# A change to a kernel

A Trainium2 kernel in raw Bass. Each change is traced through the code before it is run; then its result is given, and at the end why.

## The inputs

From the reference program:

~~~python
D_MODEL = 1024
BATCH = 1
SEQ = 256
DEPTH = 2
D_MIX = D_MODEL
MLA_HEADS = 8
NOPE_DIM = 64
ROPE_DIM = 32
V_DIM = 64
QK_DIM = NOPE_DIM + ROPE_DIM
Q_RANK = 256
KV_RANK = 128
MLA_WIDTH = MLA_HEADS * V_DIM
LRU_WIDTH = D_MIX - MLA_WIDTH
LRU_BLOCKS = 8
LRU_BLOCK = LRU_WIDTH // LRU_BLOCKS
CONV_WIDTH = 4
LRU_C = 8.0
IN_SPLITS = (Q_RANK, Q_RANK + KV_RANK, Q_RANK + KV_RANK + ROPE_DIM,
             Q_RANK + KV_RANK + ROPE_DIM + LRU_WIDTH)
IN_COLS = Q_RANK + KV_RANK + ROPE_DIM + 2 * LRU_WIDTH
D_FF = 2816
N_EXPERTS = 8
TOP_K = 2
D_FF_EXPERT = 3584
N_DENSE = (DEPTH + 1) // 2
N_MOE = DEPTH // 2
ROPE_THETA = 10000.0
Q_BLOCK = 128
EPS = 1e-6
kernel_name = "hymba_mla_rglru_moe_adaln_trunk"
~~~

The reference program's inputs, by name, type and shape:

~~~text
x: float32 [1, 256, 1024]
c: float32 [1, 1024]
positions: int32 [1, 256]
w_ada: float32 [2, 2, 1024, 3072]
b_ada: float32 [2, 2, 3072]
norm_gain: float32 [2, 2, 1024]
w_in: float32 [2, 1024, 1440]
latent_gain: float32 [2, 384]
w_q_up: float32 [2, 256, 768]
w_kv_up: float32 [2, 128, 1024]
q_gain: float32 [2, 96]
k_gain: float32 [2, 96]
conv_w: float32 [2, 4, 512]
conv_b: float32 [2, 512]
w_a: float32 [2, 8, 64, 64]
b_a: float32 [2, 512]
w_x: float32 [2, 8, 64, 64]
b_x: float32 [2, 512]
lru_lambda: float32 [2, 512]
out_gain: float32 [2, 1024]
w_out: float32 [2, 1024, 1024]
ffn_w_gate: float32 [1, 1024, 2816]
ffn_w_up: float32 [1, 1024, 2816]
ffn_w_down: float32 [1, 2816, 1024]
router_w: float32 [1, 1024, 8]
moe_w_gate: float32 [1, 8, 1024, 3584]
moe_w_up: float32 [1, 8, 1024, 3584]
moe_w_down: float32 [1, 8, 3584, 1024]
~~~

## The kernel

This version passes the check below. Parts that the changes do not touch are left out, as marked.

~~~python
from contextlib import ExitStack
import numpy as np
import concourse.bass as bass
from concourse import mybir
from concourse.alu_op_type import AluOpType as ALU
F32 = mybir.dt.float32
F32R = mybir.dt.float32r
I32 = mybir.dt.int32
U32 = mybir.dt.uint32
ACT = mybir.ActivationFunctionType
AX = mybir.AxisListType.X
P = 128
# ... lines 13 to 17 left out
EFT = 4
SLOTS = 7
SPLITS = 3
# ... lines 21 to 25 left out
def trunk(nc, x_in, c_in, pos_in, w_ada, b_ada, norm_gain, w_in, latent_gain, w_q_up, w_kv_up, q_gain, k_gain,
          conv_w, conv_b, w_a, b_a, w_x, b_x, lru_lambda, out_gain, w_out, ffn_gate, ffn_up, ffn_down,
          router_w, moe_gate, moe_up, moe_down, out):
    _, SEQ, D = x_in.shape
# ... lines 30 to 42 left out
    NE = router_w.shape[2]
    D_FFE = moe_gate.shape[3]
    LAT = Q_RANK + KV_RANK + ROPE
    NT = SEQ // P
    KD = D // P
# ... lines 48 to 50 left out
    EW = EFT * P
    ECHUNKS = D_FFE // EW
# ... lines 53 to 56 left out
    with ExitStack() as ctx:
        def sb(name, cols, dt=F32):
            return ctx.enter_context(nc.sbuf_tensor(name, [P, cols], dt))
# ... lines 60 to 64 left out
        def sem(name):
            if name not in sems:
                sems[name] = ctx.enter_context(nc.semaphore(name))
            return sems[name]
        ps = ctx.enter_context(nc.psum_tensor("ps", [P, 8, 512], F32))
        PIECE = KD * EW
        HALFP = PIECE // 2
        arena = sb("arena", SLOTS * PIECE)
        CELL = 3 * D
        CELLS = SLOTS * PIECE // CELL
        WORK0 = 3
        work = arena[:, WORK0 * CELL:CELLS * CELL]
        x = sb("x", NT * D)[:, :].rearrange("p (t d) -> p t d", t=NT)
        hT, hTr = (v[:, :].rearrange("p (k n) -> p k n", k=KD) for v in two_views("hT", KD * SEQ))
        F, Fr = two_views("F", 3724)
        ident = sb("ident", P)
        ones = sb("ones", P)
        zero = sb("zero", 2)
        iota = sb("iota", SEQ)
        colA = sb("colA", 126)
        colB = sb("colB", 96)
        adav = sb("adav", 4 * 24)[:, :].rearrange("p (a n) -> p a n", a=4)
        adaA = sb("adaA", 4 * KD)[:, :].rearrange("p (a n) -> p a n", a=4)
        cact = sb("cact", KD)
        hb = sb("hb", 16)
        m2ls = sb("m2ls", 2 * LT)
        st = sb("st", 48)
        rs = sb("rs", 48)
        mx = sb("mx", 2 * H)
        den = sb("den", 2 * H)
# ... lines 95 to 101 stand in the diff
        tokens, tokensr = two_views("tokens", 3 * D)
        def part(buf, at, *dims):
            n = int(np.prod(dims))
            v = buf[:, at:at + n]
            if len(dims) == 1:
                return v
            names = "abcd"[:len(dims)]
            return v.rearrange(f"p ({' '.join(names)}) -> p {' '.join(names)}",
                               **{k: d for k, d in zip(names[1:], dims[1:])})
        xn = part(F, 0, NT, D)
        gr = part(F, 0, LT, SEQ)
        cT = part(F, 1024, 3, SEQ)
        xp = part(F, 1792, LT, SEQ + TAPS - 1)
        mask = part(F, 2828, SEQ)
        gains = part(F, 3084, 4, QK)
        cs = part(F, 3468, NT, 2, HALF)
        rw = part(F, 3532, KD, NE)
        tri = part(F, 3596, P)
# ... lines 120 to 144 left out
        f_tg = part(F, 0, FT * SEQ)
        f_hid = part(F, FT * SEQ, FT * SEQ)
        hh = part(tokensr, 0, KD, SEQ)
        hl = hTr
        fh = part(tokensr, KD * SEQ, 2, FT * SEQ)
        fl = part(Fr, 2 * FT * SEQ, 2, FT * SEQ)
        hTh = part(tokensr, 0, KD, P)
        hTl = part(tokensr, KD * P, KD, P)
        fTh = part(tokensr, 2 * KD * P, EFT, P)
        fTl = part(tokensr, (2 * KD + EFT) * P, EFT, P)
        hnat = part(F, 0, NT, D)
        e_tg = part(F, 2048, EW)
        e_hid = part(F, 2560, EW)
        sel = part(F, 3072, NT, P)
        swT = part(F, 3328, NT * P)
        ynat = hT[:, 0:KD // 2, :].rearrange("p k n -> p (k n)")
        gate_cols = ynat.rearrange("p (k n) -> p k n", k=KD)
        gate_row = hT[:, KD // 2:KD, :].rearrange("p k n -> p (k n)")
        pos_i = sb("pos_i", NT, I32)
        pos_f = sb("pos_f", NT)
# ... lines 165 to 168 left out
        SPLIT0, TOKENS = CELLS, CELLS + 2 * SPLITS * HALFP // CELL
        def place(cell, cols):
            if cell < CELLS:
                return arena[:, cell * CELL:cell * CELL + cols]
            if cell < TOKENS:
                return split[:, (cell - SPLIT0) * CELL:(cell - SPLIT0) * CELL + cols]
# ... lines 175 to 178 left out
        units.append(("d", CHUNKS - 1))
        fills = [("ada", 0, k, c, []) for k, c in enumerate((0, 1, 2, 4, 5, 6, 7, 8))]
        fills += [("win", 0, i, SPLIT0 + i, []) for i in range(4)]
# ... lines 182 to 204 stand in the diff
            ("wout", 1, 1, 10, []),
            ("wout", 1, 2, 11, []),
        ]
        pieces = [("g", 0), ("u", 0)]
        for c in range(1, ECHUNKS):
            pieces += [("g", c), ("u", c), ("d", c - 1)]
        pieces.append(("d", ECHUNKS - 1))
        NP = len(pieces)
        HP = 2 * NP
        assert NP % SLOTS == 0 and HP % SPLITS == 0
        for i in range(SLOTS):
            fills.append(("moe", 0, i, None, {0: [("z_done", 2)], 2: [("rg_ps", 2)], 3: [("wout_done", 2)]}.get(i, [])))
        n_dma = {"ada": 1, "win": 1, "wout": 1, "small": 6}
        landed, total = {}, {}
        for kind, a, i, cell, _ in fills:
            if kind in n_dma:
                total[cell] = total.get(cell, 0) + 16 * n_dma[kind]
                landed[kind, a, i] = (cell, total[cell])
        def fill_sem(cell):
            return sem("small_in" if cell is None else f"place{cell}_in")
        def wait_fill(eng, kind, a, i):
            cell, value = landed[kind, a, i]
            eng.wait_ge(fill_sem(cell), value)
            return cell
# ... lines 229 to 248 stand in the diff
                at = piece_slot(i) * PIECE
                es = bass.ds(e, 1)
                if kind == "d":
                    src = moe_down[0, es, c * EW:(c + 1) * EW, :].rearrange("e (f p) n -> p (e f) n", p=P)
                    dst = part(arena, at, EFT, D)
                else:
                    w = moe_gate if kind == "g" else moe_up
# ... lines 256 to 262 stand in the diff
                    piece(i, 0)
                    continue
                if kind == "ffn":
                    f = slice(i * FW, (i + 1) * FW)
                    for u, src, dims in (("g", ffn_gate[0][:, f].rearrange("(k p) f -> p k f", p=P), (KD, FW)),
                                         ("u", ffn_up[0][:, f].rearrange("(k p) f -> p k f", p=P), (KD, FW)),
                                         ("d", ffn_down[0][f, :].rearrange("(f p) n -> p f n", p=P), (FT, D))):
                        sp.dma_start(part(unit(u, i), 0, *dims), src).then_inc(sem(f"ffn_{u}{i % 3}_in"), 16)
                    continue
                s = fill_sem(cell)
                if kind == "ada":
                    sp.dma_start(place(cell, 3 * D), w_ada[a // 2, a % 2, i * P:(i + 1) * P, :]).then_inc(s, 16)
                elif kind == "win":
                    sp.dma_start(part(place(cell, 2 * IN_COLS), 0, 2, IN_COLS),
                                 w_in[a, i * 2 * P:(i + 1) * 2 * P, :].rearrange("(k p) n -> p k n", p=P))\
                        .then_inc(s, 16)
                elif kind == "wout":
                    n = min(3, KD - 3 * i)
                    sp.dma_start(part(place(cell, n * D), 0, n, D),
                                 w_out[a, i * 3 * P:(i * 3 + n) * P, :].rearrange("(k p) n -> p k n", p=P))\
                        .then_inc(s, 16)
                else:
                    sp.dma_start(wq, w_q_up[a].rearrange("(k p) n -> p k n", p=P)).then_inc(s, 16)
                    sp.dma_start(wkv, w_kv_up[a]).then_inc(s, 16)
                    for g, w in enumerate((w_a, w_x)):
                        pair = w[a].rearrange("(i two) r c -> two r i c", two=2)
                        for two in range(2):
                            r = slice(64 * two, 64 * two + 64)
# ... lines 291 to 304 stand in the diff
        @block.gpsimd
        def _(pool):
            g = nc.gpsimd
            g.memset(ident[:, :], 0.0).then_inc(sem("g0"), 1)
            g.memset(ones[:, :], 1.0).then_inc(sem("g0"), 1)
            g.memset(zero[:, :], 0.0).then_inc(sem("g0"), 1)
            g.memset(tri, 1.0).then_inc(sem("g0"), 1)
            g.memset(mask, 0.0).then_inc(sem("g0"), 1)
            for i, f in enumerate(inv_freq):
                g.memset(ivf[:, i:i + 1], f).then_inc(sem("g0"), 1)
            pool.wait_ge(sem("g0"), 5 + HALF)
            g.affine_select(out=ident[:, :], in_=ident[:, :], compare_op=ALU.not_equal, fill=1.0, base=0,
# ... lines 317 to 321 left out
            g.iota(iota[:, :], pattern=[[1, SEQ]], base=0, channel_multiplier=0,
                   allow_small_or_imprecise_dtypes=True).then_inc(sem("consts"), 1)
            def ada(a):
                for k in range(KD):
                    w = place(wait_fill(pool, "ada", a, k), 3 * D)
                    n = (a - 1) * KD + k
                    if k == 0:
                        g.tensor_scalar(w, w, cact[:, 0:1], 0.0, ALU.mult, ALU.add).then_inc(sem("ada_step1"), 1)
                    else:
                        g.tensor_scalar(w, w, cact[:, k:k + 1], 0.0, ALU.mult, ALU.add).then_inc(sem("g_prod"), 1)
                        pool.wait_ge(sem("g_prod"), n - a + 1)
                        g.tensor_tensor(w, w, prev, ALU.add).then_inc(sem("ada_step1"), 1)
                    pool.wait_ge(sem("ada_step1"), n + 1)
# ... lines 335 to 354 left out
        def _(pe):
            mm = nc.tensor.matmul
            tr = nc.tensor.transpose
            def ada_reduce(a):
                if a == 0:
                    pe.wait_ge(sem("ada_step0"), KD)
                else:
                    pe.wait_ge(sem("ada_step1"), KD * a)
# ... lines 363 to 365 left out
                last.then_inc(sem("ada_red"), 1)
# ... lines 367 to 383 left out
            def mixer(l):
# ... lines 385 to 388 left out
                parts = [part(place(wait_fill(pe, "win", l, i), 2 * IN_COLS), 0, 2, IN_COLS) for i in range(4)]
                def win(k, a, b):
# ... lines 391 to 404 left out
                last.then_inc(sem("z_done"), 1)
# ... lines 406 to 482 left out
                parts = [part(place(wait_fill(pe, "wout", l, i), 3 * D), 0, 3, D) for i in range(3)]
# ... lines 484 to 488 left out
                last.then_inc(sem("wout_done"), 1)
# ... lines 490 to 493 left out
            def dense():
                norm_transposes(1)
                def triple(out_, w, xh, xl, first, last_):
                    h, lo = (s[:, w[0], w[1]:w[1] + P] for s in (wh, wl))
                    mm(out_, h, xh, start=first, stop=False, skip_group_check=True)
                    mm(out_, h, xl, start=False, stop=False, skip_group_check=True)
                    return mm(out_, lo, xh, start=False, stop=last_, skip_group_check=True)
# ... lines 501 to 525 left out
            def experts():
# ... lines 527 to 530 left out
                for t in range(NT):
                    for k in range(KD):
                        last = mm(ps[:, 4, t * NE:(t + 1) * NE], hT[:, k, t * P:(t + 1) * P], rw[:, k, :],
                                  start=(k == 0), stop=(k == KD - 1))
                last.then_inc(sem("lg_ps"), 1)
                for t in range(NT):
                    for j in range(KD):
                        last = tr(ps[:, 2 * t + j // 4, (j % 4) * P:(j % 4 + 1) * P], hT[:, j, t * P:(t + 1) * P],
                                  ident[:, :])
                last.then_inc(sem("hnat_ps"), 1)
                pe.wait_ge(sem("chosen"), 1)
                mm(ps[:, 5, 0:NE], tri, rs[:, 0:NE], start=True, stop=True)
                mm(ps[:, 5, NE:2 * NE], ones[:, :], rs[:, 0:NE], start=True, stop=False)
                mm(ps[:, 5, NE:2 * NE], tri, rs[:, NE:2 * NE], start=False, stop=True)
                mm(ps[:, 6, 0:NE], ones[:, :], rs[:, 0:NE], start=True, stop=False)
                mm(ps[:, 6, 0:NE], ones[:, :], rs[:, NE:2 * NE], start=False, stop=True).then_inc(sem("rank_ps"), 1)
                pe.wait_ge(sem("hnat"), 2)
                pe.wait_ge(sem("meta"), 1)
                pe.wait_ge(sem("gate_cols"), 1)
                for j in range(KD):
                    last = mm(ps[:, 6 + j // 4, (j % 4) * P:(j % 4 + 1) * P], gate_cols[:, j, :], ident[:, :],
# ... lines 552 to 578 stand in the diff
                    mm(out_, xh, h, start=first, stop=False, skip_group_check=True)
                    mm(out_, xh, lo, start=False, stop=False, skip_group_check=True)
                    return mm(out_, xl, h, start=False, stop=last_, skip_group_check=True)
                for j in range(HP):
                    kind, c = pieces[j // 2]
# ... lines 584 to 589 stand in the diff
                    if kind == "d":
                        for f in range(EFT // 2):
                            ff = half * EFT // 2 + f
                            for n in range(2):
                                last = triple(ps[:, 4 + n, :], fTh[:, ff, :], fTl[:, ff, :],
                                              (j % SPLITS, f * D + n * 512), 512, c == 0 and ff == 0,
                                              c == ECHUNKS - 1 and ff == EFT - 1)
                    else:
                        for k in range(KD // 2):
                            kk = half * KD // 2 + k
# ... lines 600 to 618 stand in the diff
            tr(ps[:, 0, 0:126], rowsA[0:126, :], ident[0:126, 0:126])
            tr(ps[:, 0, P:P + 96], rowsB[0:96, :], ident[0:96, 0:96]).then_inc(sem("cols_ps"), 1)
            pe.wait_ge(sem("cols_in"), 1)
# ... lines 622 to 628 left out
        def _(act):
            A = nc.scalar.activation
            r = rowsA
            s = sem("rowsA_in")
# ... lines 633 to 648 left out
            A(cact[:, :], colA[:, C0:C0 + KD], ACT.Tanh, scale=0.5).then_inc(sem("a_set"), 1)
            A(m2ls[:, :], colA[:, LM:LM + 8], ACT.Abs).then_inc(sem("a_set"), 1)
            act.wait_ge(sem("a_set"), 2)
            A(m2ls[:, :], m2ls[:, :], ACT.Exp, scale=-1.0).then_inc(sem("a_set"), 1)
            act.wait_ge(sem("ang"), 1)
            A(cs.rearrange("p t i n -> p i t n"), ang, ACT.Sin).then_inc(sem("cs"), 1)
            roots = [0]
            def root(n):
                roots[0] += 1
                act.wait_ge(sem("ms"), roots[0])
                A(rs[:, 0:n], st[:, 0:n], ACT.Sqrt).then_inc(sem("root"), 1)
            def norm(n, meanwhile=None):
# ... lines 661 to 664 left out
                for t in range(NT):
                    A(xn[:, t, :], x[:, t, :], ACT.Square, accum_out=st[:, t:t + 1]).then_inc(sem("ss_n"), 1)
# ... lines 667 to 680 left out
            def mixer(l):
# ... lines 682 to 690 left out
                A(xp[:, :, TAPS - 1:], bank2(6).rearrange("p (i n) -> p i n", i=LT), ACT.Copy).then_inc(sem("xp"), 1)
                act.wait_ge(sem("rec_ps"), 2 * l + 2)
                A(gr, bank2(0).rearrange("p (i n) -> p i n", i=LT), ACT.Copy).then_inc(sem("rec_sb"), 1)
                act.wait_ge(sem("rec_sb"), l + 1)
                A(lq, gr, ACT.Square).then_inc(sem("g_sq"), 1)
# ... lines 696 to 716 left out
                A(lq, lq, ACT.Tanh, scale=GELU_B).then_inc(sem("g_tanh"), 1)
# ... lines 718 to 741 left out
                A(PT[:, 1, :, :].rearrange("p h n -> p (h n)"), bank2(2), ACT.Copy).then_inc(sem("pT_a"), 1)
                act.wait_ge(sem("pT_ps"), 2 * l + 2)
                A(PT[:, 0, :, :].rearrange("p h n -> p (h n)"), bank2(0), ACT.Copy).then_inc(sem("pT_a"), 1)
                act.wait_ge(sem("lq_free"), l + 1)
                A(lq, la, ACT.Sqrt).then_inc(sem("lroot"), 1)
                act.wait_ge(sem("rec"), l + 1)
                A(la, lx, ACT.Square).then_inc(sem("recsq"), 1)
                act.wait_ge(sem("o_sb"), l + 1)
                for t in range(NT):
                    last = A(PT[:, t, 0:H // 2, :].rearrange("p h n -> p (h n)"),
# ... lines 752 to 756 left out
                A(rbc, rbc, ACT.Sqrt).then_inc(sem("rbc_root"), 1)
                act.wait_ge(sem("onT_ps"), l + 1)
                for i in range(2):
                    last = A(mT[:, i, :], ps[:, 0, i * SEQ:(i + 1) * SEQ], ACT.Copy,
                             scale=colA[:, OG + 8 * l + i:OG + 8 * l + i + 1])
                last.then_inc(sem("mT_a"), 1)
                act.wait_ge(sem("wout_done"), l + 1)
                gate_evac(2 * l)
            def dense():
                def high(n):
                    kind, c = units[n]
# ... lines 768 to 778 stand in the diff
                        .then_inc(sem("hh"), 1)
                for n, (kind, c) in enumerate(units):
                    if kind == "u":
                        act.wait_ge(sem("f_wused"), n + 1)
                        A(f_tg, ps[:, 2 * (c % 2), :], ACT.Tanh, scale=0.5).then_inc(sem("f_tanh"), 1)
                        act.wait_ge(sem("f_hid"), c + 1)
                        A(fh[:, c % 2, :], f_hid, ACT.Copy).then_inc(sem("fh"), 1)
                    if n + SPLITS < len(units):
                        high(n + SPLITS)
                act.wait_ge(sem("f_wused"), len(units))
                gate_evac(1)
            def experts():
                norm(3)
                act.wait_ge(sem("hnat_ps"), 1)
                A(hnat[:, 0, :], bank2(0), ACT.Copy).then_inc(sem("hnat"), 1)
# ... lines 794 to 818 stand in the diff
                        A(e_tg, ps[:, 2 * (c % 2), :], ACT.Tanh, scale=0.5).then_inc(sem("e_tanh"), 1)
                    if j in turn_after:
# ... lines 821 to 828 stand in the diff
                    dense()
                else:
                    experts()
        @block.vector
        def _(dve):
            v = nc.vector
            chain = [0]
            def link(ins):
                chain[0] += 1
                ins.then_inc(sem("dve"), 1)
                dve.wait_ge(sem("dve"), chain[0])
# ... lines 840 to 855 left out
            for i in range(KD):
                w = place(wait_fill(dve, "ada", 0, i), 3 * D)
# ... lines 858 to 901 left out
            def norm(n, meanwhile=None):
# ... lines 903 to 909 left out
                for a in ((0,), (1,), (2, 3), ())[n]:
                    dve.wait_ge(sem("ada_red"), a + 1)
# ... lines 912 to 948 left out
            def mixer(l):
# ... lines 950 to 1047 left out
                v.tensor_copy(PT[:, 2, :, :].rearrange("p h n -> p (h n)"), bank2(4)).then_inc(sem("pT_d"), 1)
# ... lines 1049 to 1083 left out
                dve.wait_ge(sem("mT_a"), l + 1)
                v.tensor_copy(mark[:, 9:10], cact[:, 0:1]).then_inc(sem("mT"), 1)
                dve.wait_ge(sem("wout_done"), l + 1)
                residual(2 * l)
# ... lines 1088 to 1093 stand in the diff
                dve.wait_ge(sem("hT_dve"), 2)
                for half in range(2):
                    hs = slice(4 * half, 4 * half + 4)
                    dve.wait_ge(sem("hh"), half + 1)
                    v.tensor_tensor(hl[:, hs, :], hT[:, hs, :], hh[:, hs, :].bitcast(F32), ALU.subtract)\
                        .then_inc(sem("hl"), 1)
                low(1)
                low(2)
                for n, (kind, c) in enumerate(units):
                    if kind == "u":
# ... lines 1104 to 1110 left out
                        v.tensor_tensor(fl[:, c % 2, :], f_hid, fh[:, c % 2, :].bitcast(F32), ALU.subtract)\
# ... lines 1112 to 1116 left out
            def experts():
# ... lines 1118 to 1138 left out
                v.tensor_copy(hnat[:, 1, :], bank2(2)).then_inc(sem("hnat"), 1)
# ... lines 1140 to 1143 left out
                for t in range(NT):
                    one = part(F, 2584 + 64 * t, 2, 8)
                    link(v.tensor_scalar(one[:, 1, :], one[:, 1, :], st[:, 8 + t:9 + t], None, ALU.mult))
                    link(v.scalar_tensor_tensor(out=wts[:, t, :], in0=one[:, 0, :], scalar=st[:, 10 + t:11 + t],
                                                in1=one[:, 1, :], op0=ALU.mult, op1=ALU.add))
                dve.wait_ge(sem("rank_ps"), 1)
                pm = posm.rearrange("p t e -> p (t e)")
                link(v.scalar_tensor_tensor(out=pm, in0=ps[:, 5, 0:NT * NE], scalar=1.0, in1=rs[:, 0:NT * NE],
                                            op0=ALU.add, op1=ALU.mult))
                link(v.tensor_scalar(pm, pm, -1.0, None, ALU.add))
                cnt = part(F, 2700, NE)
                tmp = part(F, 2708, NE)
                inc = part(F, 2716, NE)
                per = part(F, 2724, NE)
                link(v.tensor_copy(cnt, ps[:, 6, 0:NE]))
# ... lines 1159 to 1217 stand in the diff
                        b = 2 * (c % 2)
                        v.scalar_tensor_tensor(out=e_tg, in0=e_tg, scalar=1.0, in1=ps[:, b, :], op0=ALU.add,
                                               op1=ALU.mult).then_inc(sem("e_mid"), 1)
                        dve.wait_ge(sem("e_mid"), p * ECHUNKS + c + 1)
                        v.scalar_tensor_tensor(out=e_hid, in0=e_tg, scalar=0.5, in1=ps[:, b + 1, :], op0=ALU.mult,
                                               op1=ALU.mult).then_inc(sem("e_hid"), 1)
                    if j in turn_after:
                        c = turn_after[j]
                        dve.wait_ge(sem("fT_hi"), p * ECHUNKS + c + 1)
# ... lines 1227 to 1242 stand in the diff
                    dense()
                else:
                    experts()
# ... lines 1246 to 1248 left out
def kernel(**inputs):
# ... lines 1250 to 1253 left out
    for name in _INS:
        a = np.ascontiguousarray(inputs[name])
        arrays[f"in_{name}"] = a
        args.append(nc.dram_tensor(f"in_{name}", a.shape, mybir.dt.from_np(a.dtype), kind="ExternalInput").ap())
    shape = arrays["in_x"].shape
    args.append(nc.dram_tensor("out_x", shape, F32, kind="ExternalOutput").ap())
# ... lines 1260 to 1262 left out
~~~

## The check

Each version is built for the chip and then run in the instruction-level simulator with its race detector on. The run must end, and the outputs must be finite and agree with the reference within bounds. A version can fail by a data race, a semaphore race, a deadlock, NaN or inf, wrong values, a read of memory that it has not written, or a refusal by the build. The simulator fills memory that was never written with NaN and refuses most reads of bytes that still belong to an earlier tile. The race detector takes semaphore waits and drains, with what follows from them, as order. Queue order serves between TensorE's matmuls and transposes, except in the row-tile case below; on another engine it does not order a compute instruction's write after an earlier compute instruction's read, whatever the distance. It also counts as data races, when nothing orders them, two engines on one PSUM bank and 32-partition quadrant, reads included; two matmuls from different row tiles of one tiling mode into one bank and quadrant; and two Pool instructions in which different Q7 cores both read or both write the same 16 partitions, the cores being counted from each operand's start partition. A wait on an engine's compute instruction covers its earlier compute instructions. Most reads of SBUF or PSUM bytes last written under another tensor's name are refused, padding included.

## Change 1, to the kernel above

~~~diff
--- before.py
+++ after.py
@@ -95,7 +95,7 @@
         mark = sb("mark", 16)
         posm = sb("posm", NT * NE)[:, :].rearrange("p (t e) -> p t e", t=NT)
         wts = sb("wts", NT * NE)[:, :].rearrange("p (t e) -> p t e", t=NT)
-        meta = sb("meta", 2 * 2 * NE + 1, I32)
+        meta = sb("meta", 2 * (2 * NE + 1) + 1, I32)
         split, splitr = two_views("split", 2 * SPLITS * HALFP)
         wh = splitr[:, 0:SPLITS * HALFP].rearrange("p (s n) -> p s n", s=SPLITS)
         wl = splitr[:, SPLITS * HALFP:].rearrange("p (s n) -> p s n", s=SPLITS)
@@ -182,23 +182,23 @@
         fills += [("small", 0, 0, None, [("wbd_zero", 1)])]
         fills += [("ada", 1, k, c, w) for k, (c, w) in enumerate((
             (TOKENS, []), (0, [("ada_step0", 2)]), (1, [("ada_step0", 3)]), (2, [("ada_step0", 4)]),
-            (TOKENS, [("ada_step1", 2)]), (0, [("ada_step1", 3)]), (9, [("z_done", 1)]), (12, [("z_done", 1)])))]
-        fills += [("wout", 0, 0, 1, [("ada_step1", 4)]), ("wout", 0, 1, 2, [("ada_step1", 5)]),
-                  ("wout", 0, 2, 0, [("ada_step1", 7)])]
-        ada2 = [("ada", 2, k, c, w) for k, (c, w) in enumerate((
-            (11, [("z_done", 1)]), (10, [("z_done", 1)]), (TOKENS, [("ada_step1", 6)]), (0, [("wout_done", 1)]),
-            (1, [("ada_red", 2)]), (2, [("wout_done", 1)]), (0, [("ada_step1", 13)]), (1, [("ada_step1", 14)])))]
-        ada3 = [("ada", 3, k, (2, 0)[k % 2], [("ada_step1", 15 + k if k < 2 else 16 + k)]) for k in range(KD)]
+            (0, [("ada_step1", 3)]), (1, [("ada_step1", 4)]), (2, [("ada_step1", 5)]), (0, [("ada_step1", 6)])))]
+        fills += [("wout", 0, i, SPLIT0 + i, [("z_done", 1)]) for i in range(3)]
+        fills += [("ada", 2, k, c, w) for k, (c, w) in enumerate((
+            (1, [("ada_step1", 7)]), (2, [("ada_step1", 8)]), (12, []), (1, [("ada_step1", 10)]),
+            (2, [("ada_step1", 11)]), (12, [("ada_step1", 12)]), (1, [("ada_step1", 13)]), (2, [("ada_step1", 14)])))]
+        ada3 = [("ada", 3, k, (1, 0)[k % 2], [("ada_step1", 16) if k == 0 else ("ada_red", 2) if k == 1 else
+                                              ("ada_step1", 16 + k)]) for k in range(KD)]
         ffn = [("ffn", 0, c, WORK0 + 2 * (c % 3),
                 [("f_lo", units.index(("d", c - 3)) + 1) if c >= 3 else ("wout_done", 1)]) for c in range(CHUNKS)]
-        fills += ada2[:3] + [ffn[0], ada2[3], ffn[1], ada2[4], ada2[5], ffn[2], ada2[6], ada2[7]]
+        fills += ffn[:3]
         for c in range(3, CHUNKS):
             fills += [ffn[c], ada3[c - 3]]
         assert CHUNKS - 3 == KD
         fills += [
-            ("win", 1, 0, 2, [("ada_step1", 24)]),
+            ("win", 1, 0, 1, [("ada_step1", 24)]),
             ("win", 1, 1, 6, [("f_lo", 3 * CHUNKS)]),
-            ("win", 1, 2, 1, [("ada_red", 3)]),
+            ("win", 1, 2, 2, [("ada_red", 3)]),
             ("win", 1, 3, 0, [("ada_red", 4)]),
             ("small", 1, 0, None, [("wbd_zero", 2)]),
             ("wout", 1, 0, 9, [("f_wused", 3 * CHUNKS)]),
@@ -229,20 +229,25 @@
         def unit(kind, c):
             at = (WORK0 + 2 * (c % 3)) * CELL + "gud".index(kind) * HALFP
             return arena[:, at:at + HALFP]
+        TABLE = 2 * NE + 1
+        COUNT = 2 * TABLE
         def piece_slot(i):
             return i % SLOTS
         def piece_half(j):
+            j = j % HP
             at = piece_slot(j // 2) * PIECE + (j % 2) * HALFP
             return arena[:, at:at + HALFP]
         def bank2(b, n=2):
             return ps[:, b:b + n, :].rearrange("p b n -> p (b n)")
         up_done = {c: 2 * pieces.index(("u", c)) + 1 for c in range(ECHUNKS)}
-        turn_after = {up_done[c] + 2: c for c in range(ECHUNKS)}
+        turn_after = {up_done[c] + (2 if c < ECHUNKS - 1 else 1): c for c in range(ECHUNKS)}
+        GATHER_AFTER = up_done[ECHUNKS - 1]
+        SWT_AFTER = SPLIT_H_AFTER = GATHER_AFTER + 2
+        assert (ECHUNKS - 1) % 2 == 0
         silu_after = {j: c for c, j in up_done.items()}
         block = ctx.enter_context(nc.Block())
         @block.sync
         def _(sp):
-            sp.wait_ge(sem("rowsA_in"), 16 * 9)
             sp.dma_start(x[:, :, :], x_in[0].rearrange("(t p) d -> p t d", p=P)).then_inc(sem("x_in"), 16)
             def piece(i, e):
                 kind, c = pieces[i]
@@ -256,7 +261,9 @@
                     src = w[0, es, :, c * EW:(c + 1) * EW].rearrange("e (k p) f -> p (e k) f", p=P)
                     dst = part(arena, at, KD, EW)
                 sp.dma_start(dst, src).then_inc(sem(f"piece{piece_slot(i)}_in"), 16)
-            for kind, a, i, cell, waits in fills:
+            for n, (kind, a, i, cell, waits) in enumerate(fills):
+                if n == 1:
+                    sp.wait_ge(sem("rowsA_in"), 16 * 9)
                 for name, value in waits:
                     sp.wait_ge(sem(name), value)
                 if kind == "moe":
@@ -291,14 +298,19 @@
                             sp.dma_start(wbd[r, g, :, r], pair[two]).then_inc(s, 16)
             def rest(p, e, n0, n1):
                 for i in range(n0, n1):
-                    sp.wait_ge(sem("w_lo"), p * HP + 2 * (i - SLOTS) + 2)
+                    n = i + (pieces[min(i + 1, NP - 1)] == ("d", 0))
+                    if pieces[i] != ("d", 0):
+                        sp.wait_ge(sem("w_lo"), p * HP + 2 * (n - SLOTS) + 2)
                     piece(i, e)
             rest(0, 0, SLOTS, NP)
             sp.wait_ge(sem("meta"), 1)
-            passes = sp.value_load(meta[0:1, 4 * NE:4 * NE + 1], min_val=NE, max_val=2 * NE)
+            passes = sp.value_load(meta[0:1, COUNT:COUNT + 1], min_val=NE, max_val=2 * NE)
+            AHEAD = (SPLITS + 1) // 2
+            rest(1, sp.value_load(meta[0:1, 1:2], min_val=0, max_val=NE - 1), 0, AHEAD)
             with sp.Fori(1, passes) as p:
-                e = sp.value_load(meta[0:1, bass.ds(p, 1)], min_val=0, max_val=NE - 1)
-                rest(p, e, 0, NP)
+                e, e_next = (sp.value_load(meta[0:1, bass.ds(q, 1)], min_val=0, max_val=NE - 1) for q in (p, p + 1))
+                rest(p, e, AHEAD, NP)
+                rest(p + 1, e_next, 0, AHEAD)
             sp.wait_ge(sem("x_final"), 1)
             sp.dma_start(out[0].rearrange("(t p) d -> p t d", p=P), x[:, :, :]).then_inc(sem("out"), 16)
             sp.wait_ge(sem("out"), 16)
@@ -552,27 +564,39 @@
                               start=True, stop=True)
                 last.then_inc(sem("gate_ps"), 1)
                 pe.wait_ge(sem("gate_row"), 1)
-                for i in range(SPLITS + 1):
-                    mm(ps[:, 7, 0:1], ident[:, :], zero[:, 0:1], start=True, stop=True)\
-                        .then_inc(sem("w_used" if i else "spread_ps"), 1)
-                passes = pe.value_load(meta[0:1, 4 * NE:4 * NE + 1], min_val=NE, max_val=2 * NE)
+                for i in range(SPLITS):
+                    mm(ps[:, 7, 0:1], ident[:, :], zero[:, 0:1], start=True, stop=True).then_inc(sem("w_used"), 1)
+                gather(0)
+                weights(0)
+                passes = pe.value_load(meta[0:1, COUNT:COUNT + 1], min_val=NE, max_val=2 * NE)
                 with pe.Fori(0, passes) as p:
                     one_pass(p)
-            def one_pass(p):
-                pe.wait_ge(sem("x_add"), p + 1)
+                spread(passes, 0)
+                spread(passes, 1)
+            def gather(p):
                 pe.wait_ge(sem("sel"), 2 * p + 1)
-                mm(ps[:, 6, 0:1], ident[:, :], zero[:, 0:1], start=True, stop=True)
+                mm(ps[:, 2, 0:1], ident[:, :], zero[:, 0:1], start=True, stop=True)
                 for k in range(KD):
                     for t in range(NT):
-                        last = mm(ps[:, k // 4, (k % 4) * P:(k % 4 + 1) * P], hnat[:, t, k * P:(k + 1) * P],
+                        last = mm(ps[:, 2 + k // 4, (k % 4) * P:(k % 4 + 1) * P], hnat[:, t, k * P:(k + 1) * P],
                                   sel[:, t, :], start=(t == 0), stop=(t == NT - 1))
                     if k % 4 == 3:
                         last.then_inc(sem("gath_ps"), 1)
+            def weights(p):
                 pe.wait_ge(sem("sel"), 2 * p + 2)
                 mm(ps[:, 7, 0:1], ident[:, :], zero[:, 0:1], start=True, stop=True)
                 for t in range(NT):
-                    last = tr(ps[:, 6, t * P:(t + 1) * P], sel[:, t, :], ident[:, :])
+                    last = tr(ps[:, 7, t * P:(t + 1) * P], sel[:, t, :], ident[:, :])
                 last.then_inc(sem("swT_ps"), 1)
+            def spread(p, t):
+                pe.wait_ge(sem("y_sb"), p + 1)
+                pe.wait_ge(sem("x_add"), 2 * p + t + 1)
+                mm(ps[:, 2, 0:1], ident[:, :], zero[:, 0:1], start=True, stop=True)
+                for half in range(2):
+                    last = mm(ps[:, 2 + half, :], swT[:, t * P:(t + 1) * P], ynat[:, half * 512:(half + 1) * 512],
+                              start=True, stop=True)
+                last.then_inc(sem("spread_ps"), 1)
+            def one_pass(p):
                 def triple(out_, xh, xl, at, n, first, last_):
                     b, c0 = at
                     h, lo = wh[:, b, c0:c0 + n], wl[:, b, c0:c0 + n]
@@ -584,6 +608,8 @@
                     half = j % 2
                     if kind == "g" and c == 0:
                         pe.wait_ge(sem("hT_lo"), 2 * p + half + 1)
+                    if kind == "g" and c == 1 and half == 0:
+                        pe.wait_ge(sem("x_add"), 2 * p + 3)
                     if kind == "d" and half == 0:
                         pe.wait_ge(sem("fT_lo"), p * ECHUNKS + c + 1)
                     pe.wait_ge(sem("w_lo"), p * HP + j + 1)
@@ -600,19 +626,20 @@
                             last = triple(ps[:, 2 * (c % 2) + (kind == "u"), :], hTh[:, kk, :], hTl[:, kk, :],
                                           (j % SPLITS, k * EW), EW, kk == 0, kk == KD - 1)
                     last.then_inc(sem("w_used"), 1)
+                    if j in (0, 2):
+                        spread(p, j // 2)
+                    if j == GATHER_AFTER:
+                        gather(p + 1)
                     if j in turn_after:
                         c = turn_after[j]
                         pe.wait_ge(sem("e_hid"), p * ECHUNKS + c + 1)
+                        if c == 1:
+                            pe.wait_ge(sem("swT"), p + 1)
                         for f in range(EFT):
                             last = tr(ps[:, 6 + c % 2, f * P:(f + 1) * P], e_hid[:, f * P:(f + 1) * P], ident[:, :])
                         last.then_inc(sem("fT_ps"), 1)
-                pe.wait_ge(sem("swT"), p + 1)
-                pe.wait_ge(sem("y_sb"), p + 1)
-                for i in range(4):
-                    t, half = i // 2, i % 2
-                    last = mm(ps[:, i, :], swT[:, t * P:(t + 1) * P], ynat[:, half * 512:(half + 1) * 512],
-                              start=True, stop=True)
-                    last.then_inc(sem("spread_ps"), 1)
+                    if j == SWT_AFTER:
+                        weights(p + 1)
             pe.wait_ge(sem("consts"), 1)
             pe.wait_ge(sem("rowsA_in"), 16 * 9)
             pe.wait_ge(sem("rowsB_in"), 16)
@@ -768,11 +795,8 @@
                     act.wait_ge(sem(f"ffn_{kind}{c % 3}_in"), 16 * (c // 3 + 1))
                     if n >= SPLITS:
                         act.wait_ge(sem("f_wused"), n - SPLITS + 1)
-                    else:
-                        act.wait_ge(sem("ada_step1"), 11)
                     A(wh[:, n % SPLITS, :], unit(kind, c), ACT.Copy).then_inc(sem("f_hi"), 1)
                 norm(1, lambda: [high(n) for n in range(SPLITS)])
-                act.wait_ge(sem("ada_step1"), 12)
                 for half, ready in enumerate(("hT_act", "hT_dve")):
                     act.wait_ge(sem(ready), 2)
                     A(hh[:, 4 * half:4 * half + 4, :], hT[:, 4 * half:4 * half + 4, :], ACT.Copy)\
@@ -794,25 +818,29 @@
                 act.wait_ge(sem("w_dif"), 1)
                 A(st[:, 8:10], st[:, 8:10], ACT.Exp).then_inc(sem("w_exp"), 1)
                 act.wait_ge(sem("meta"), 1)
-                passes = act.value_load(meta[0:1, 4 * NE:4 * NE + 1], min_val=NE, max_val=2 * NE)
+                passes = act.value_load(meta[0:1, COUNT:COUNT + 1], min_val=NE, max_val=2 * NE)
+                for j in range(SPLITS):
+                    high(0, j)
+                high_h(0)
                 with act.Fori(0, passes) as p:
                     one_pass(p)
-            def one_pass(p):
-                def high(j):
-                    i = j // 2
-                    act.wait_ge(sem(f"piece{piece_slot(i)}_in"), 16 * (NP // SLOTS * p + i // SLOTS + 1))
-                    act.wait_ge(sem("w_used"), p * HP + j + 1)
-                    A(wh[:, j % SPLITS, :], piece_half(j), ACT.Copy).then_inc(sem("w_hi"), 1)
-                high(0)
-                high(1)
+            def high(p, j):
+                i = j // 2
+                n = NP // SLOTS * p + i // SLOTS + 1
+                act.wait_ge(sem(f"piece{piece_slot(i)}_in"), 16 * n)
+                act.wait_ge(sem("w_used"), p * HP + j + 1)
+                A(wh[:, j % SPLITS, :], piece_half(j), ACT.Copy).then_inc(sem("w_hi"), 1)
+            def high_h(p):
                 for half in range(2):
                     act.wait_ge(sem("gath_ps"), 2 * p + half + 1)
-                    A(hTh[:, half * 4:half * 4 + 4, :].rearrange("p k n -> p (k n)"), ps[:, half, :], ACT.Copy)\
+                    A(hTh[:, half * 4:half * 4 + 4, :].rearrange("p k n -> p (k n)"), ps[:, 2 + half, :], ACT.Copy)\
                         .then_inc(sem("hT_hi"), 1)
-                act.wait_ge(sem("swT_ps"), p + 1)
-                A(swT, ps[:, 6, 0:NT * P], ACT.Copy).then_inc(sem("swT"), 1)
-                high(2)
+            def one_pass(p):
                 for j in range(HP):
+                    if j == 3:
+                        act.wait_ge(sem("spread_ps"), 2 * p + 2)
+                        act.wait_ge(sem("swT_ps"), p + 1)
+                        A(swT, ps[:, 7, 0:NT * P], ACT.Copy).then_inc(sem("swT"), 1)
                     if j in silu_after:
                         c = silu_after[j]
                         act.wait_ge(sem("w_used"), p * HP + j + 1 + SPLITS)
@@ -821,8 +849,9 @@
                         act.wait_ge(sem("fT_ps"), p * ECHUNKS + turn_after[j] + 1)
                         A(fTh.rearrange("p k n -> p (k n)"), ps[:, 6 + turn_after[j] % 2, :], ACT.Copy)\
                             .then_inc(sem("fT_hi"), 1)
-                    if j + SPLITS < HP:
-                        high(j + SPLITS)
+                    if j == SPLIT_H_AFTER:
+                        high_h(p + 1)
+                    high(p, j + SPLITS)
             for l in range(DEPTH):
                 mixer(l)
                 if l == 0:
@@ -1088,6 +1117,8 @@
             def dense():
                 def low(n):
                     dve.wait_ge(sem("f_hi"), n + 1)
+                    if n in (1, 2):
+                        dve.wait_ge(sem("ada_step1"), 15)
                     v.tensor_tensor(wl[:, n % SPLITS, :], unit(*units[n]), wh[:, n % SPLITS, :].bitcast(F32),
                                     ALU.subtract).then_inc(sem("f_lo"), 1)
                 norm(1, lambda: low(0))
@@ -1159,59 +1190,76 @@
                 link(v.tensor_scalar(per, cnt, float(P), 1.0, ALU.is_gt, ALU.add))
                 link(v.tensor_scalar(tmp, per, 0.0, 1.0, ALU.mult, ALU.add))
                 link(v.tensor_tensor_scan(inc, tmp, per, 0.0, ALU.mult, ALU.add))
-                link(v.tensor_copy(meta[:, 4 * NE:], inc[:, NE - 1:NE]))
+                link(v.tensor_copy(meta[:, COUNT:], inc[:, NE - 1:NE]))
                 link(v.tensor_tensor(inc, inc, per, ALU.subtract))
-                started = part(F, 2740, 2 * NE, NE)
-                starts = part(F, 2900, 2 * NE, NE)
-                pass_of = iota[:, 0:2 * NE].unsqueeze(2).broadcast_to([P, 2 * NE, NE])
-                link(v.tensor_tensor(started, inc.unsqueeze(1).broadcast_to([P, 2 * NE, NE]), pass_of, ALU.is_le))
-                link(v.tensor_tensor(starts, started, inc.unsqueeze(1).broadcast_to([P, 2 * NE, NE]), ALU.mult))
-                expert_of = part(F, 3040, 2 * NE)
-                first_of = part(F, 3056, 2 * NE)
+                started = part(F, 2732, TABLE, NE)
+                starts = part(F, 2872, TABLE, NE)
+                pass_of = iota[:, 0:TABLE].unsqueeze(2).broadcast_to([P, TABLE, NE])
+                link(v.tensor_tensor(started, inc.unsqueeze(1).broadcast_to([P, TABLE, NE]), pass_of, ALU.is_le))
+                link(v.tensor_tensor(starts, started, inc.unsqueeze(1).broadcast_to([P, TABLE, NE]), ALU.mult))
+                expert_of = part(F, 3012, TABLE)
+                first_of = part(F, 3032, TABLE)
                 link(v.tensor_reduce(expert_of, started, AX, ALU.add))
                 link(v.tensor_reduce(first_of, starts, AX, ALU.max))
                 link(v.tensor_scalar(expert_of, expert_of, -1.0, None, ALU.add))
-                link(v.tensor_tensor(first_of, iota[:, 0:2 * NE], first_of, ALU.subtract))
+                link(v.tensor_tensor(first_of, iota[:, 0:TABLE], first_of, ALU.subtract))
                 link(v.tensor_scalar(first_of, first_of, 1.0, None, ALU.min))
-                link(v.tensor_copy(meta[:, 0:2 * NE], expert_of))
-                link(v.tensor_copy(meta[:, 2 * NE:4 * NE], first_of))
+                link(v.tensor_copy(meta[:, 0:TABLE], expert_of))
+                link(v.tensor_copy(meta[:, TABLE:COUNT], first_of))
                 v.tensor_copy(mark[:, 14:15], cact[:, 0:1]).then_inc(sem("meta"), 1)
                 for j in range(KD):
                     last = v.tensor_scalar(gate_cols[:, j, :], ones[:, :], adav[:, 3, 16 + j:17 + j], None, ALU.mult)
                 last.then_inc(sem("gate_cols"), 1)
                 dve.wait_ge(sem("gate_ps"), 1)
                 v.tensor_copy(gate_row, bank2(6)).then_inc(sem("gate_row"), 1)
+                v.memset(swT, 0.0)
+                v.memset(ynat, 0.0).then_inc(sem("y_sb"), 1)
                 v.tensor_copy(mark[:, 2:3], cact[:, 0:1]).then_inc(sem("x_add"), 1)
-                passes = dve.value_load(meta[0:1, 4 * NE:4 * NE + 1], min_val=NE, max_val=2 * NE)
+                select(0)
+                low(0, 0)
+                low_h(0)
+                low(0, 1)
+                low(0, 2)
+                passes = dve.value_load(meta[0:1, COUNT:COUNT + 1], min_val=NE, max_val=2 * NE)
                 with dve.Fori(0, passes) as p:
-                    e = dve.value_load(meta[0:1, bass.ds(p, 1)], min_val=0, max_val=NE - 1)
-                    second = dve.value_load(meta[0:1, bass.ds(p + 2 * NE, 1)], min_val=0, max_val=1)
-                    one_pass(p, e, second)
-                dve.wait_ge(sem("x_add"), passes + 1)
+                    one_pass(p)
+                add(passes, 0)
+                add(passes, 1)
+                dve.wait_ge(sem("x_add"), 2 * passes + 3)
                 v.tensor_copy(mark[:, 15:16], cact[:, 0:1]).then_inc(sem("x_final"), 1)
-            def one_pass(p, e, second):
-                def low(j):
-                    dve.wait_ge(sem("w_hi"), p * HP + j + 1)
-                    v.tensor_tensor(wl[:, j % SPLITS, :], piece_half(j), wh[:, j % SPLITS, :].bitcast(F32),
-                                    ALU.subtract).then_inc(sem("w_lo"), 1)
-                slots = iota[:, bass.ds(second * P, P)]
-                dve.wait_ge(sem("spread_ps"), 4 * p + 1)
-                for t in range(NT):
-                    last = v.tensor_scalar(sel[:, t, :], slots, posm[:, t, bass.ds(e, 1)], None, ALU.is_equal)
-                last.then_inc(sem("sel"), 1)
-                low(0)
+            def low(p, j):
+                dve.wait_ge(sem("w_hi"), p * HP + j + 1)
+                v.tensor_tensor(wl[:, j % SPLITS, :], piece_half(j), wh[:, j % SPLITS, :].bitcast(F32),
+                                ALU.subtract).then_inc(sem("w_lo"), 1)
+            def low_h(p):
                 for half in range(2):
                     dve.wait_ge(sem("hT_hi"), 2 * p + half + 1)
-                    v.tensor_tensor(hTl[:, half * 4:half * 4 + 4, :].rearrange("p k n -> p (k n)"), ps[:, half, :],
+                    v.tensor_tensor(hTl[:, half * 4:half * 4 + 4, :].rearrange("p k n -> p (k n)"),
+                                    ps[:, 2 + half, :],
                                     hTh[:, half * 4:half * 4 + 4, :].rearrange("p k n -> p (k n)").bitcast(F32),
                                     ALU.subtract).then_inc(sem("hT_lo"), 1)
-                for t in range(NT):
-                    last = v.tensor_scalar(sel[:, t, :], slots, posm[:, t, bass.ds(e, 1)],
-                                           wts[:, t, bass.ds(e, 1)], ALU.is_equal, ALU.mult)
-                last.then_inc(sem("sel"), 1)
-                low(1)
-                low(2)
+            def select(p, weigh=(False, True)):
+                e = dve.value_load(meta[0:1, bass.ds(p, 1)], min_val=0, max_val=NE - 1)
+                second = dve.value_load(meta[0:1, bass.ds(p + TABLE, 1)], min_val=0, max_val=1)
+                slots = iota[:, bass.ds(second * P, P)]
+                for weighted in weigh:
+                    if weighted:
+                        dve.wait_ge(sem("gath_ps"), 2 * p + 2)
+                    for t in range(NT):
+                        place_ = posm[:, t, bass.ds(e, 1)]
+                        last = v.tensor_scalar(sel[:, t, :], slots, place_, wts[:, t, bass.ds(e, 1)] if weighted
+                                               else None, ALU.is_equal, *((ALU.mult,) if weighted else ()))
+                    last.then_inc(sem("sel"), 1)
+            def add(p, t):
+                dve.wait_ge(sem("spread_ps"), 2 * p + t + 1)
+                v.tensor_tensor(x[:, t, :], x[:, t, :], bank2(2), ALU.add).then_inc(sem("x_add"), 1)
+            def one_pass(p):
                 for j in range(HP):
+                    if j in (0, 2):
+                        add(p, j // 2)
+                    if j == 10:
+                        dve.wait_ge(sem("swT_ps"), p + 1)
+                        select(p + 1, (False,))
                     if j in silu_after:
                         c = silu_after[j]
                         dve.wait_ge(sem("e_tanh"), p * ECHUNKS + c + 1)
@@ -1227,16 +1275,14 @@
                         v.tensor_tensor(fTl.rearrange("p k n -> p (k n)"), ps[:, 6 + c % 2, :],
                                         fTh.rearrange("p k n -> p (k n)").bitcast(F32), ALU.subtract)\
                             .then_inc(sem("fT_lo"), 1)
-                    if j + SPLITS < HP:
-                        low(j + SPLITS)
-                dve.wait_ge(sem("w_used"), (p + 1) * HP + SPLITS)
-                v.tensor_tensor(ynat, bank2(4), gate_row, ALU.mult).then_inc(sem("y_sb"), 1)
-                for i in range(4):
-                    t, half = i // 2, i % 2
-                    dve.wait_ge(sem("spread_ps"), 4 * p + 2 + i)
-                    xs = x[:, t, half * 512:(half + 1) * 512]
-                    last = v.tensor_tensor(xs, xs, ps[:, i, :], ALU.add)
-                last.then_inc(sem("x_add"), 1)
+                    if j == GATHER_AFTER + 1:
+                        select(p + 1, (True,))
+                    if j == SPLIT_H_AFTER:
+                        low_h(p + 1)
+                    if j == HP - 1:
+                        dve.wait_ge(sem("w_used"), (p + 1) * HP + SPLITS)
+                        v.tensor_tensor(ynat, bank2(4), gate_row, ALU.mult).then_inc(sem("y_sb"), 1)
+                    low(p, j + SPLITS)
             for l in range(DEPTH):
                 mixer(l)
                 if l == 0:
~~~

### Trace

1. Hunks, in order.
   - `meta` widens to 35 columns.
   - Fills: ada/wout cells and waits and two layer-1 win cells are redealt, and the first three ffn fills now follow ada 2.
   - `TABLE`=17, `COUNT`=34; `piece_half` wraps; `turn_after` puts the last chunk at +1; `GATHER_AFTER` and `SWT_AFTER` appear.
   - sp: the rowsA wait moves; `rest` merges a wait; pieces load ahead.
   - PE: `gather` (banks 2, 3), `weights` (bank 7) and `spread` (banks 2, 3) are split out and moved across passes.
   - ACT dense: two `ada_step1` waits go. ACT experts: `high`, `high_h`, swT at j=3.
   - DVE: dense `low` gains a wait; tables grow to 17; `swT` and `ynat` get memsets; `select`, `add`, `low_h` move.

2. Constants. ECHUNKS = 3584/512 = 7, NP = 21, HP = 42. PIECE = 4096, HALFP = 2048, CELL = 3072, CELLS = 9, SPLIT0 = 9, TOKENS = 13. Piece order: g0 u0 g1 u1 d0 g2 u2 d1 ... g6(17) u6(18) d5(19) d6(20). `up_done` = 3, 7, 13, 19, 25, 31, 37.

3. Tables in F: `started` 2732..2868, `starts` 2872..3008, `expert_of` 3012..3029, `first_of` 3032..3049, all below `sel` at 3072. `per` ends at 2732. For p = passes ≤ 16, index 16 exists, and p+TABLE ≤ 33 < 35. The entry gives expert 7, second 1: legal and harmless.

4. Fill cells. Is any overwritten early? With n = 8(a-1)+k, a product is read as `prev` at n+1, so reuse needs step n+2.
   - ada1 k5 (cell 1, n=5) is followed by ada2 k0 with `ada_step1` 7.
   - ada2 k6 (cell 1, n=14) is followed by ada3 k0 with 16.
   - ada1 k7 in cell 0 is freed by `ada_red` 2, and ada2 k7 in cell 2 by `ada_red` 3 before win.
   - ada3 k6 (n=22) in cell 1 is freed at 24.
   - Cell 12 for ada2 k2 has no wait of its own, but sp already waited `z_done` 1 for wout.
   - Dense wl slots 1 and 2 touch cell 12, whose last ada product is n=13. `dve.wait_ge(sem("ada_step1"), 15)` covers its read as `prev`.
   - Removed ACT waits: wh lies in cells 9 and 10, held last by wout, which the layer-0 `wout_done` wait covers. Tokens cell 13 now holds only ada1 k0, done long before `ada_red` 2.

5. sp piece loading. Slot reuse needs w_lo = p*42+2(i-7)+2. For i=3, n=4 gives p*42-4, the same value that i=4 (d0) would need, so skipping d0's wait is sound. `rest(1, .., 0, 2)` waits 30 and 32. The loop then loads 2..20 and the next pass's 0 and 1. `high(p, j+3)` reaches j=44, i=22, slot 1, count 3p+4, which matches a next-pass piece 1. All three extra halves (pieces 0, 0, 1) have loads. w_used is 3 beforehand, and reuse of slot j%3 needs j+1: it agrees.

6. Start of the passes on DVE, in order: memset swT; memset ynat (y_sb 1); mark (x_add 1); `select(0)` with sel 1 and sel 2; `low(0,0)` (w_lo 1); `low_h(0)` half 0 (hT_lo 1, reads bank 2); half 1 (hT_lo 2, reads bank 3); `low(0,1)`; `low(0,2)`. The memset of `ynat` overwrites `gate_cols`, closed by the `gate_ps` wait. `swT` 3328..3584 overlaps `rw`, whose PE readers precede `gate_ps` too.

7. Does PE wait for `low_h(0)` before reusing banks 2 and 3? At j=0: `pe.wait_ge(sem("hT_lo"), 2 * p + half + 1)` is 1, then w_lo ≥ 1. After the matmuls comes `spread(0, 0)`: `y_sb` ≥ 1 and `x_add` ≥ 1, both raised in step 6 before `select(0)`. It writes `ps[:, 2 + half, :]`, so bank 3 as well. The DVE read of bank 3 is known done only at hT_lo 2, first waited for at j=1. ACT's read of bank 3 in `high_h(0)` is likewise covered only by hT_hi 2. Nothing orders the bank 3 write after either read. For p ≥ 1, y_sb p+1 comes at j=41 of the former pass, after `low_h` at j=39, so only pass 0 is exposed.

8. `turn_after` now: 5, 9, 15, 21, 27, 33 and 38. For c=2, d1 is j=14, 15 and the turn comes after 15. For c=6, d5 is j=38, 39, yet the turn comes after 38. Is `fTh` free then? It is one buffer, `part(tokensr, 2 * KD * P, EFT, P)`. After j=38, PE transposes chunk 6 and raises fT_ps to 7p+7. ACT at j=38 waits for just that and writes all of `fTh`. PE at j=39 is still due to read `fTh[:, 2..3]` for d5. PE's waits there are only w_lo p*42+40; half 1 takes no fT_lo wait. ACT waits for no w_used of j=39 before the copy: its latest was for `high(p,40)` at j=37, w_used p*42+41, meaning halves through 37. So the write and the read are unordered in every pass. `fTl` has the same hole: DVE waits fT_hi only, and writes while j=39 reads. The values could be wrong as well.

9. Remaining places.
   - Spread/add: `spread(p,1)` waits x_add 2p+2 from `add(p,0)`; g1 at j=4 waits 2p+3 before bank 2. Both close.
   - swT: ACT at j=3 waits spread_ps 2p+2, and PE waits swT p+1 at the c=1 turn before bank 7.
   - `gather(p+1)` after 37 uses banks 2 and 3 of chunk 5, released by e_hid at the turn after 33.
   - `weights(p+1)` after 39 uses bank 7, read for chunk 5 before the fT_lo wait at j=38.
   - `select` at j=10 waits swT_ps p+1; the weighted one at 38 waits gath_ps 2p+4.
   - Queue order for a cycle: DVE's weighted select at 38 comes after turn 6, whose transposes precede `weights`; the halves 39 to 41 need lows issued by j=38. No cycle appears.
   - Last pass: `spread(passes, t)` waits y_sb passes+1, raised at j=41; the final x_add wait is 2*passes+3, and 1+2(passes+1) equals it.

10. Ranking. Met first is the bank 3 conflict in pass 0: `spread(0,0)` against the reads of `high_h(0)` and `low_h(0)`. It has no ordering wait, even if timing spaces them. Next, certain to lack order in every pass, is `fTh`/`fTl` overwritten at the early last turn while d5's second half reads them. Both are data races; wrong values would be only a consequence of the second. The forecast is a data race.

Verdict before the run: it fails with a data race (chance of passing: 3 in 100).

### Result

The version failed with a data race.

~~~text
PsumBankConflict: PSUM bank conflict (core 0): PE WRITE(ps) and the earlier DVE READ(ps) both use PSUM bank 3, partitions 0-31, and nothing orders them: the earlier instruction is DVE instruction #506 and engine PE is only synchronized with DVE instructions through #505.
Prior Instruction I-5595 : DVE TensorTensor wait:S[hT_hi]>=2 out=[dt.float32r@tokens_r_set+1536:[[3072, 128], [1, 512]]] in=[dt.float32@ps_set+1536:[[4096, 128], [1, 512]], dt.float32@tokens_r_set+512:[[3072, 128], [1, 512]]] op=AluOpType.subtract  update:S[hT_lo]++1
Current Instruction I-3199 :  PE Matmult out=[dt.float32@ps_set+1536:[[4096, 128], [1, 512]]] in=[dt.float32@hT_set+512:[[2048, 128], [1, 512]], dt.float32@F_set+3328:[[3724, 128], [1, 128]]] start_tensor_calc=True stop_tensor_calc=True tile_size=(128, 128) tile_position=(0, 0)  update:S[spread_ps]++1
~~~

## Trying a fix

Step 7 found this: DVE #506, raising `hT_lo` to 2, reads bank 3, while PE's `spread(0, 0)` is ordered only through #505. Raising `x_add` after `low_h(0)` supplies the order once. Step 8's `fTh`/`fTl` hole needs ACT to await half 39.

~~~diff
--- before.py
+++ after.py
@@ -848,4 +848,6 @@
                     if j in turn_after:
                         act.wait_ge(sem("fT_ps"), p * ECHUNKS + turn_after[j] + 1)
+                        if turn_after[j] == ECHUNKS - 1:
+                            act.wait_ge(sem("w_used"), p * HP + j + 2 + SPLITS)
                         A(fTh.rearrange("p k n -> p (k n)"), ps[:, 6 + turn_after[j] % 2, :], ACT.Copy)\
                             .then_inc(sem("fT_hi"), 1)
@@ -1215,8 +1217,8 @@
                 v.memset(swT, 0.0)
                 v.memset(ynat, 0.0).then_inc(sem("y_sb"), 1)
-                v.tensor_copy(mark[:, 2:3], cact[:, 0:1]).then_inc(sem("x_add"), 1)
                 select(0)
                 low(0, 0)
                 low_h(0)
+                v.tensor_copy(mark[:, 2:3], cact[:, 0:1]).then_inc(sem("x_add"), 1)
                 low(0, 1)
                 low(0, 2)
~~~

`x_add` 1 now follows both reads of `low_h(0)`, and through `hT_hi` both ACT reads. At j=38 ACT waits for `w_used` p*42+43, so half 39 has read `fTh` and `fTl`. The new risk is a cycle, but half 39 needs only `w_lo` p*42+40, issued at j=36, and no `x_add` is needed before `low_h(0)`. A fault in left-out lines, hidden so far, is the larger doubt. Chance of passing: 83 in 100.

The patched version passed the check.

The pass confirms that the two edits together satisfy the check, though the patched version was not run on a chip; neither edit was run alone, so the `fTh` wait is not proven by a run. Both add real order, and the early last turn stays; ACT's last `fTh` copy, and through `fT_hi` DVE's last `fTl` write, now follow half 39. PE's `e_hid` 7p+7 wait stands ahead of the `fT_ps` that ACT awaits first, so beyond that the added wait needs only `w_lo`.

## Why change 1 failed

The check's rule decides: two engines on one PSUM bank and quadrant need an order, reads included. Before the change the spread closed the pass, behind the j = 1 wait.

The second fault falls under another rule: a write after another engine's read needs a wait that covers the reading instruction. `fT_ps` counts PE only up to the transposes, and half 39 comes after them.

The Trainium skill's PSUM page says that such overlap in a bank raises `PSUM_COLLISION` and spoils reads. The hazard is real, but half 0's matmuls stand between, so overlap on a chip is not shown (not run).

The trace in hindsight. The forecast of the change was right. Step 7 decided it: it named the spread, bank 3 and the missing `hT_lo` value of 2, which match the message; that only pass 0 is exposed follows from the code, not from the message. Step 10 is false where it makes wrong values a consequence of the second fault only: `spread(0, 0)` overwrites the gathered data in bank 3, so a read that came after it would also get wrong values. The second fault, in step 8, holds by the code: ACT's latest `w_used` wait before its copy, p*42+41, covers halves through 37, and its `fT_ps` wait extends that only through half 38 and the transposes. The failing run stopped before showing it, and the patched version mends it without a run that tests it alone. The pass supports the closings in steps 4, 5 and 9, on lines that the patch keeps. The deciding steps 7 and 8 rest on printed lines; step 4 also relies on left-out ones, such as where `prev` is set.

To carry over. When PSUM work moves to another place in a pass, list for each bank it touches the last access by every other engine, and check in every pass, the first included, that the waits before it cover that access and not only an earlier part of it.
